# A change to a kernel

A Trainium2 kernel in raw Bass. Each change is traced through the code before it is run; then its result is given, and at the end why.

## The inputs

From the reference program:

~~~python
D_MODEL = 1024
BATCH = 1
SEQ = 512
DEPTH = 2
NORM_EPS = 1e-6
ROPE_BASE = 10000.0
RW_HEADS = 4
RW_HEAD_DIM = 64
RW_DIM = RW_HEADS * RW_HEAD_DIM
RW_DECAY_RANK = 32
RW_A_RANK = 32
RW_V_RANK = 32
RW_GATE_RANK = 64
RW_GN_EPS = 64e-5
RW_IN = 3 * RW_DIM + RW_DECAY_RANK + RW_A_RANK + RW_GATE_RANK
RET_HEADS = 4
RET_HEAD_DIM = 64
RET_DIM = RET_HEADS * RET_HEAD_DIM
RET_CHUNK = 128
RET_IN = 4 * RET_DIM
MLA_HEADS = 8
MLA_NOPE = 64
MLA_ROPE = 32
MLA_V = 64
MLA_Q_RANK = 384
MLA_KV_RANK = 256
MLA_DIM = MLA_HEADS * MLA_V
MLA_IN = MLA_Q_RANK + MLA_KV_RANK + MLA_ROPE
ATTN_BLOCK = 128
IN_DIM = RW_IN + RET_IN + MLA_IN
MIX_DIM = RW_DIM + RET_DIM + MLA_DIM
D_FF = -(-(8 * D_MODEL) // (3 * 256)) * 256
N_EVEN = (DEPTH + 1) // 2
N_ODD = DEPTH // 2
RG_WIDTH = D_MODEL
RG_HEADS = 8
RG_HEAD_DIM = RG_WIDTH // RG_HEADS
RG_CONV = 4
RG_C = 8.0
RG_CONV_LEFT = 2
SC_WIDTH = D_MODEL
SC_CONV = 3
SC_CONV_LEFT = 1
EVEN_IN = 2 * RG_WIDTH + 4 * SC_WIDTH
GLA_HEADS = 4
def setup_inputs(seed=0):
    out = dict(first_inputs(seed))
    for name, value in second_inputs(seed + 1).items():
        if name != "x":
            out[name + "_2"] = value
    return out
def setup_inputs(seed=0):
    import zlib
    import numpy as np
    out = dict(_drawn_inputs(seed))
    spreads = {}
    factors = {'rw_gn_b': 3.125,
     'rw_v0': 28.192,
     'mla_q_norm': 3.71,
     'rg_gate_b_2': 8.0,
     'rw_v1': 6.404,
     'rw_v2': 6.641}
    for name, (base, spread) in spreads.items():
        noise = np.random.default_rng([zlib.crc32(name.encode()), seed]).standard_normal(out[name].shape)
        drawn = base * np.exp(spread * noise) if base else spread * noise
        out[name] = jnp.asarray(drawn.astype(out[name].dtype))
    for name, factor in factors.items():
        out[name] = (out[name] * factor).astype(out[name].dtype)
    return out
~~~

## The kernel

This version passes the check below. Parts that the changes do not touch are left out, as marked.

~~~python
from contextlib import ExitStack
import numpy as np
import concourse.bass as bass
from concourse import mybir
ALU = mybir.AluOpType
ACT = mybir.ActivationFunctionType
F32 = mybir.dt.float32
F32R = mybir.dt.float32r
I32 = mybir.dt.int32
AX_X = mybir.AxisListType.X
P = 128
D = 1024
T = 512
NT = T // P
DT = D // P
DEPTH = 2
EPS = 1e-6
RW_H, RW_HD = 4, 64
RW_DIM = RW_H * RW_HD
# ... lines 20 to 22 left out
RW_CHUNK = 64
NC = T // RW_CHUNK
HALF_E = float(np.exp(-0.5))
RET_H = 4
MLA_H, MLA_NOPE, MLA_ROPE, MLA_V = 8, 64, 32, 64
# ... lines 28 to 57 left out
def _con(name, n):
    CON[name] = (sum(c for _, c in CON.values()), n)
_con("ident", P)
_con("ones", P)
_con("inv_freq", 2)
FIRST_CON = 2 * P + 2
for _name in ("ones64", "rot_ret", "upper", "upper_strict", "lower", "lower_strict",
              "upper_pair", "lower_pair", "causal"):
# ... lines 66 to 71 stand in the diff
NCON = sum(c for _, c in CON.values())
def constants():
    c = np.zeros((P, NCON), np.float32)
    def put(name, a):
        o, n = CON[name]
        c[:, o:o + n] = a
    i = np.arange(P)
# ... lines 79 to 89 left out
    put("rot_ret", rot)
    rot = np.zeros((P, MLA_ROPE))
    for m in range(MLA_ROPE):
        if m < 16:
            rot[MLA_NOPE + m + 16, m] = -1.0
# ... lines 95 to 100 stand in the diff
    put("lower_strict", same & (row > col))
    put("upper_pair", (row // 2 == col // 2) & (row < col))
    put("lower_pair", (row // 2 == col // 2) & (row > col))
    for b in LEVELS:
        put(f"lower_off{b}", (row // (2 * b) == col // (2 * b)) & (row // b > col // b))
    put("causal", np.where(col <= row, 0.0, NEG))
    inv = np.stack([
        np.float32(10000.0) ** (-(np.float32(2) * (i % 32).astype(np.float32)) / np.float32(64)),
# ... lines 109 to 165 left out
        return np.concatenate([cols(w, s, P) for s in starts], axis=1)
# ... lines 167 to 210 left out
    return np.concatenate([out[name].ravel() for name, _ in slab_plan()])
# ... lines 212 to 215 left out
    def put(name, v):
        o, n = PAR[name]
        a[:, o:o + n] = v.reshape(n, P).T
    for l in range(DEPTH):
        for name, src in (("attn_norm", "attn_norm"), ("mu", "rw_mu"), ("w0", "rw_w0"), ("a0", "rw_a0"),
                          ("k_k", "rw_k_k"), ("k_a", "rw_k_a"), ("r_k", "rw_r_k"), ("gn_w", "rw_gn_w"),
                          ("gn_b", "rw_gn_b"), ("q_norm", "mla_q_norm"), ("kv_norm", "mla_kv_norm"),
                          ("ffn_norm", "ffn_norm")):
# ... lines 224 to 256 left out
        self.sem, self.value = None, 0
    def up(self, sem):
        self.given[id(sem)] = self.given.get(id(sem), 0) + 1
        self.sem, self.value = sem, self.given[id(sem)]
        return sem
    def next(self, sem, n=1):
        self.seen[id(sem)] = self.seen.get(id(sem), 0) + n
        return self.seen[id(sem)]
def two_blocks(nc, x_in, pos_in, slabs_in, par_in, small_in, gates_in, con_in, out):
    with ExitStack() as ctx:
        def sb(name, shape, dt=F32):
            return ctx.enter_context(nc.sbuf_tensor(name, shape, dt))
        def sem(name):
            return ctx.enter_context(nc.semaphore(name))
# ... lines 271 to 281 left out
        con = sb("con", [P, NCON])
# ... lines 283 to 289 left out
        stat = sb("stat", [P, 4, MLA_H * NT])
# ... lines 291 to 294 left out
        decay_end = sb("decay_end", [P, 2, NC])
        gla_dec = sb("gla_dec", [P, 3, 2, NC])
        banks = [ctx.enter_context(nc.psum_tensor(f"bank{i}", [P, T], F32)) for i in range(BANKS)]
        def A(t, n=1):
            return arena[:, t:t + n, :]
        def R(t):
            return arena_split[:, t, :]
        def flat(t, n):
            return arena[:, t:t + n, :].rearrange("p a b -> p (a b)")
        def cst(name):
            o, n = CON[name]
            return con[:, o:o + n]
# ... lines 307 to 318 left out
        psum_ready, act_released, dve_released = sem("psum_ready"), sem("act_released"), sem("dve_released")
        act_done, dve_done, pool_done = sem("act_done"), sem("dve_done"), sem("pool_done")
# ... lines 321 to 352 left out
        values_ready = sem("values_ready")
        r_decayed, k_decayed, k_carried = sem("r_decayed"), sem("k_decayed"), sem("k_carried")
# ... lines 355 to 362 stand in the diff
        conv_padded = sem("conv_padded")
        conv_ready = sem("conv_ready")
# ... lines 365 to 379 left out
        plan = slab_plan()
        slab_index = {name: n for n, (name, _) in enumerate(plan)}
        split_slabs = [name for name, _ in plan if is_split(name)]
        split_index = {name: n for n, name in enumerate(split_slabs)}
        HN_HIGH, HN_LOW = 31, 39
# ... lines 385 to 391 stand in the diff
        book = {}
        order = []
# ... lines 394 to 411 left out
        def finished(key):
            return book[key][0] + 1
        def bank(key):
            return banks[book[key][0] % BANKS]
        def taken(key):
            _, who, count = book[key]
            return released[who], count
        block = ctx.enter_context(nc.Block())
        @block.tensor
        def _(pe):
            cnt = Count()
            def group(key, owner):
                n = len(order)
                if n >= BANKS:
                    _, who, count = book[order[n - BANKS]]
                    pe.wait_ge(released[who], count)
                owned[owner].append(key)
                book[key] = (n, owner, len(owned[owner]))
                order.append(key)
                return banks[n % BANKS]
# ... lines 432 to 517 left out
            def mla(l):
# ... lines 519 to 540 left out
                for u in range(len(units) + 3):
# ... lines 542 to 556 left out
                    if 0 <= u - 3 < len(units):
# ... lines 558 to 560 left out
                        if w == 0:
                            pe.wait_ge(*taken(("vt", l, NT - 1)))
# ... lines 563 to 580 left out
                             [A(2)[0:32, 0, :]])
            def retention(l):
# ... lines 583 to 606 stand in the diff
                    gemm(("rss", l, hp), "act", rows, [cst("ones64")], [A(41 + hp)[:, 0, :]])
            def rwkv(l):
                pe.wait_ge(bonus_product_ready, cnt.next(bonus_product_ready))
                for hp in range(2):
                    gemm(("bonus", l, hp), "dve", rows, [cst("ones64")], [A(37 + hp)[:, 0, :]])
                pe.wait_ge(scan_inputs_ready, cnt.next(scan_inputs_ready))
                pe.wait_ge(values_ready, cnt.next(values_ready))
                for n, src in enumerate((14, 33, 35, 27)):
                    if src == 27:
                        pe.wait_ge(k_carried, cnt.next(k_carried))
                    for hp in range(2):
                        b = group(("tok", l, n, hp), "act")
                        for j in range(NT):
                            mm = pe.transpose(b[:, j * P:(j + 1) * P], A(src + hp)[:, 0, j * P:(j + 1) * P],
# ... lines 621 to 641 stand in the diff
                    for n, b in enumerate(LEVELS):
                        pe.wait_ge(lower_off_ready, cnt.next(lower_off_ready))
                        for e in range(2):
                            if n:
                                pe.wait_ge(*taken(("Xt", l, hp, n - 1, e)))
                            else:
                                pe.wait_ge(inverse_ready, cnt.next(inverse_ready))
                            bk = group(("T1", l, hp, n, e), "act")
                            for j in range(NT):
                                js = slice(j * P, (j + 1) * P)
                                mm = pe.matmul(bk[:, js], Lo[:, e, js], Xt[:, e, js], start=(j == 0), stop=(j == 3))
                            mm.then_inc(psum_ready, 1)
                        for e in range(2):
# ... lines 655 to 657 left out
                            bk = group(("Xt", l, hp, n, e), "dve")
                            for j in range(NT):
                                js = slice(j * P, (j + 1) * P)
                                mm = pe.matmul(bk[:, js], X[:, e, js], T1[:, e, js], start=(j == 0), stop=(j == 3))
                            mm.then_inc(psum_ready, 1)
                            if n < len(LEVELS) - 1:
                                bk = group(("X", l, hp, n, e), "dve")
                                for j in range(NT):
                                    js = slice(j * P, (j + 1) * P)
                                    mm = pe.matmul(bk[:, js], T1[:, e, js], X[:, e, js], start=(j == 0), stop=(j == 3))
                                mm.then_inc(psum_ready, 1)
                    for e in range(2):
                        pe.wait_ge(*taken(("Xt", l, hp, len(LEVELS) - 1, e)))
                    bk = group(("MV", l, hp), "act")
                    pe.wait_ge(*taken(("tok", l, 0, 1)))
                    for j in range(NT):
                        for e in range(2):
                            js = slice(j * P, (j + 1) * P)
                            c0 = j * P + e * 64
# ... lines 677 to 688 stand in the diff
                    for j in range(NT):
                        for e in range(2):
                            js = slice(j * P, (j + 1) * P)
                            c0 = j * P + e * 64
                            mm = pe.matmul(bk[:, c0:c0 + 64], Xt[:, e, js], A(35 + hp)[:, 0, c0:c0 + 64],
# ... lines 694 to 744 stand in the diff
                for hp in range(2):
                    pe.wait_ge(y_squares_ready, cnt.next(y_squares_ready))
                    gemm(("yvar", l, hp), "act", rows, [cst("ones64")], [A(51 + hp)[:, 0, :]])
            pe.wait_ge(ones_loaded, 16)
            for l in range(DEPTH):
# ... lines 750 to 776 left out
                for m in range(DT // 2):
                    w = out_weights(m)
                    bk = group(("o", l, m), "dve")
# ... lines 780 to 797 left out
                            split_gemm(("up", l, 0), "dve", split_tiles(both, DT * P, DT), fn_parts, parts_step)
# ... lines 799 to 883 left out
            def gla_scores(hd):
                pe.wait_ge(gla_inputs_ready, cnt.next(gla_inputs_ready))
                for d in range(2):
                    b = group(("gs", hd, d), "dve")
                    for j in range(NT):
                        js = slice(j * P, (j + 1) * P)
                        mm = pe.matmul(b[:, js], gla_t(hd, d, 2)[:, js], gla_t(hd, d, 1)[:, js], start=(j == 0), stop=(j == NT - 1))
                    mm.then_inc(psum_ready, 1)
                for d in range(2):
                    b = group(("gkt", hd, d), "act")
                    for j in range(NT):
                        js = slice(j * P, (j + 1) * P)
                        mm = pe.transpose(b[:, js], gla_t(hd, d, 0)[:, js], cst("ident"))
# ... lines 897 to 913 stand in the diff
                    pe.wait_ge(*taken(("gkv", hd, d, GLA_PARTS[-1])))
                for eh in range(2):
                    b = group(("go", hd, eh), "act")
                    for j in range(NT):
                        js = slice(j * P, (j + 1) * P)
                        pe.matmul(b[:, js], gv(j)[:, hd * 256 + eh * P:hd * 256 + (eh + 1) * P], A(GLA_PT + hd % 2)[:, 0, js],
# ... lines 920 to 942 left out
            for m in range(DT // 2):
                w = split_tiles(split_slab(f"odd_out{m // 2}"), (m % 2) * DT * P, DT)
                bk = group(("oo", m), "act")
# ... lines 946 to 960 left out
        def _(act):
            cnt = Count()
            f = act.activation
            def copy_out(key, dst, rows=slice(0, P), n=T, scale=1.0, func=ACT.Copy):
                act.wait_ge(psum_ready, finished(key))
                b = bank(key)
                f(dst, b[rows, 0:n], func, scale=scale).then_inc(cnt.up(act_released), 1)
# ... lines 968 to 994 left out
            for l in range(DEPTH):
# ... lines 996 to 1071 left out
                for hp in range(2):
                    ins = f(A(hp)[:, 0, :], A(12 + hp)[:, 0, :], ACT.Square, scale=pr(f"k_k{l}", hp))
# ... lines 1074 to 1087 left out
                if l:
                    for hp in range(2):
                        act.wait_ge(psum_ready, finished(("vgate", l, hp)))
                        b = bank(("vgate", l, hp))
                        f(A(hp)[:, 0, :], b[:, :], ACT.Sigmoid, bias=pr(f"v0{l}", hp)).then_inc(cnt.up(act_released), 1)
                for hp in range(2):
                    act.wait_ge(psum_ready, finished(("ry", l, hp)))
                    b = bank(("ry", l, hp))
                    f(A(39 + hp)[:, 0, :], b[:, :], ACT.Copy).then_inc(cnt.up(act_done), 1)
                    f(A(41 + hp)[:, 0, :], b[:, :], ACT.Square).then_inc(cnt.up(act_released), 1)
# ... lines 1098 to 1101 left out
                for n in range(4):
                    for hp in range(2):
                        dst = A((41, 43, 45, 47)[n], 2).rearrange("p a (j d) -> p (a j) d", d=RW_DIM)
                        act.wait_ge(psum_ready, finished(("tok", l, n, hp)))
                        b = bank(("tok", l, n, hp))
                        f(dst[:, :, hp * P:(hp + 1) * P], b[:, :].rearrange("p (j d) -> p j d", d=P),
                                     ACT.Copy).then_inc(cnt.up(act_released), 1)
                for hp in range(2):
                    for e in range(2):
                        copy_out(("L", l, hp, e), A(17 + e)[:, 0, :])
                    if hp == 0:
                        act.wait_ge(mix_ret_ready, cnt.next(mix_ret_ready))
                        for i in range(2):
                            copy_out(("z", l, 2, i), A(39 + i)[:, 0, :])
                    for n in range(len(LEVELS)):
# ... lines 1117 to 1133 stand in the diff
                    f(A(51 + hp)[:, 0, :], A(49 + hp)[:, 0, :], ACT.Square).then_inc(cnt.up(y_squares_ready), 1)
                for hp in range(2):
                    deviation(("yvar", l, hp), A(51 + hp)[:, 0, :], RW_HD, 1)
                act.wait_ge(mix_rw_ready, cnt.next(mix_rw_ready))
                for k in MIX_ORDER[6:8]:
                    high(MIX_HIGH[k], A(k)[:, 0, :])
# ... lines 1140 to 1310 left out
        def _(dve):
            cnt = Count()
            tt, stt, ts, cp = dve.tensor_tensor, dve.scalar_tensor_tensor, dve.tensor_scalar, dve.tensor_copy
            MUL, ADD, SUB, MAX, MIN = ALU.mult, ALU.add, ALU.subtract, ALU.max, ALU.min
# ... lines 1315 to 1401 left out
            for l in range(DEPTH):
# ... lines 1403 to 1550 left out
                for u in range(MLA_H * NT + 3):
# ... lines 1552 to 1571 left out
                    if w >= 0:
# ... lines 1573 to 1577 left out
                        ts(A(43 + i)[:, 0, hd * 64:(hd + 1) * 64], b[:, 0:64], stat[:, 3, w:w + 1], None,
                                      MUL).then_inc(cnt.up(dve_released), 1)
                r_, k_, v_ = (lambda hp: A(10 + hp)[:, 0, :]), (lambda hp: A(12 + hp)[:, 0, :]), (
                    lambda hp: A(14 + hp)[:, 0, :])
                def removal_key():
# ... lines 1583 to 1586 left out
                    for hp in range(2):
                        invert(("kks", l, hp), 31 + hp)
                        stt(A(31 + hp)[:, 0, :], k_(hp), pr(f"k_k{l}", hp), A(31 + hp)[:, 0, :], MUL, MUL).then_inc(cnt.up(dve_done), 1)
                def keys():
                    for hp in range(2):
                        a = A(29 + hp)[:, 0, :]
                        dve.wait_ge(*taken(("z", l, 1, hp)))
                        ts(A(37 + hp)[:, 0, :], a, pr(f"k_a{l}", hp), oka[:, l, hp:hp + 1], MUL, ADD).then_inc(cnt.up(dve_done), 1)
                        dve.wait_ge(cnt.sem, cnt.value)
                        tt(k_(hp), k_(hp), A(37 + hp)[:, 0, :], MUL).then_inc(cnt.up(dve_done), 1)
                        tt(a, a, A(31 + hp)[:, 0, :], MUL).then_inc(cnt.up(dve_done), 1)
                        dve.wait_ge(cnt.sem, cnt.value)
                        stt(A(37 + hp)[:, 0, :], r_(hp), pr(f"r_k{l}", hp), k_(hp), MUL, MUL).then_inc(cnt.up(bonus_product_ready if hp else dve_done), 1)
                def decayed():
                    dve.wait_ge(decays_ready, cnt.next(decays_ready, 4))
                    for hp in range(2):
                        stt(A(33 + hp)[:, 0, :], A(31 + hp)[:, 0, :], -1.0, A(33 + hp)[:, 0, :], MUL, MUL).then_inc(cnt.up(dve_done), 1)
# ... lines 1604 to 1608 left out
                    for hp in range(2):
                        end = decay_end[:, hp, :, None].broadcast_to((P, NC, RW_CHUNK))
# ... lines 1611 to 1629 stand in the diff
                    y = A(39 + hp)[:, 0, :]
                    tt(y, y, A(hp)[:, 0, :], MUL).then_inc(cnt.up(dve_done), 1)
# ... lines 1632 to 1634 left out
                for hp in range(2):
                    dve.wait_ge(psum_ready, finished(("bonus", l, hp)))
                    b = bank(("bonus", l, hp))
                    tt(A(37 + hp)[:, 0, :], b[:, :], v_(hp), MUL).then_inc(cnt.up(dve_released), 1)
                prepare(f"out{l}_0")
                def bc(name):
                    return cst(name)[:, None, :].broadcast_to((P, NT, P))
                def four(ap):
                    return ap.rearrange("p (j t) -> p j t", t=P)
                for hp in range(2):
                    Xt, X = A(23, 2), A(21, 2)
                    for e in range(2):
                        dve.wait_ge(psum_ready, finished(("N", l, hp, e)))
                        b = bank(("N", l, hp, e))
                        tt(four(Xt[:, e, :]), four(b[:, :]), bc("upper_pair"), MUL).then_inc(cnt.up(dve_released), 1)
                        dve.wait_ge(*taken(("L", l, hp, e)))
                        tt(four(X[:, e, :]), four(A(17 + e)[:, 0, :]), bc("lower_pair"), MUL).then_inc(cnt.up(dve_done), 1)
                    dve.wait_ge(cnt.sem, cnt.value)
                    for e in range(2):
                        tt(four(X[:, e, :]), four(X[:, e, :]), bc("ident"), ADD).then_inc(cnt.up(dve_done), 1)
                        tt(four(Xt[:, e, :]), four(Xt[:, e, :]), bc("ident"), ADD).then_inc(cnt.up(inverse_ready), 1)
                    for e in range(2):
                        dve.wait_ge(psum_ready, finished(("M", l, hp, e)))
                        b = bank(("M", l, hp, e))
                        tt(four(A(51 + e)[:, 0, :]), four(b[:, :]), bc("upper_strict"), MUL).then_inc(cnt.up(dve_released), 1)
                    for n in range(len(LEVELS)):
                        for e in range(2):
                            for which, M in (("Xt", Xt), ("X", X))[:1 if n == len(LEVELS) - 1 else 2]:
                                if n:
                                    dve.wait_ge(*taken((which, l, hp, n - 1, e)))
                                dve.wait_ge(psum_ready, finished((which, l, hp, n, e)))
# ... lines 1666 to 1711 stand in the diff
                    dve.wait_ge(psum_ready, finished(("ymean", l, hp)))
                    b = bank(("ymean", l, hp))
                    y = A(49 + hp)[:, 0, :]
                    stt(y, b[:, :], -1.0 / RW_HD, y, MUL, ADD).then_inc(cnt.up(dve_released), 1)
                for hp in range(2):
                    invert(("yvar", l, hp), 51 + hp)
                    y = A(49 + hp)[:, 0, :]
                    stt(y, y, pr(f"gn_w{l}", hp), A(51 + hp)[:, 0, :], MUL, MUL).then_inc(cnt.up(dve_done), 1)
                    dve.wait_ge(cnt.sem, cnt.value)
                    stt(y, y, pr(f"gn_b{l}", hp), A(37 + hp)[:, 0, :], ADD, ADD).then_inc(cnt.up(dve_done), 1)
# ... lines 1722 to 1973 left out
        def _(pool):
            cnt = Count()
            pool.wait_ge(con_loaded, 16)
            for l in range(DEPTH):
                pool.wait_ge(krope_ready, cnt.next(krope_ready))
                pool.wait_ge(psum_ready, finished(("rv", l, 1)))
                src = A(30)[64:96]
                pool.tensor_copy(A(31, 8)[64:96], src.broadcast_to((32, 8, T))).then_inc(cnt.up(krope_spread), 1)
# ... lines 1982 to 1984 left out
                if l:
                    pool.tensor_tensor(first, first, v, ALU.subtract).then_inc(cnt.up(pool_done), 1)
                    pool.wait_ge(*taken(("vgate", l, 1)))
                    pool.wait_ge(cnt.sem, cnt.value)
                    pool.tensor_tensor(first, first, gate, ALU.mult).then_inc(cnt.up(pool_done), 1)
# ... lines 1990 to 1996 left out
                pool.tensor_tensor(A(12, 2), A(12, 2), A(35, 2), ALU.mult).then_inc(cnt.up(k_decayed), 1)
# ... lines 1998 to 2001 left out
                pool.tensor_tensor(chunked(27), chunked(12), end, ALU.mult).then_inc(cnt.up(k_carried), 1)
                pool.wait_ge(cnt.sem, cnt.value)
                for hp in range(2):
                    pool.wait_ge(*taken(("L", l, hp, 1)))
                    for n, b in enumerate(LEVELS):
                        if n:
                            pool.wait_ge(psum_ready, finished(("T1", l, hp, n - 1, 1)))
                        mask = cst(f"lower_off{b}")[:, None, :].broadcast_to((P, 2 * NT, P))
                        pool.tensor_tensor(A(19, 2).rearrange("p e (j t) -> p (e j) t", t=P),
                                                  A(17, 2).rearrange("p e (j t) -> p (e j) t", t=P), mask,
                                                  ALU.mult).then_inc(cnt.up(lower_off_ready), 1)
            total = A(8)[:, 0, :]
            for m in range(DT):
                pool.wait_ge(residual_square_ready, m + 1)
                if m:
                    pool.wait_ge(cnt.sem, cnt.value)
                    pool.tensor_tensor(total, total, A(m)[:, 0, :], ALU.add).then_inc(
# ... lines 2019 to 2024 stand in the diff
            sp.dma_start(h[:, 0:2, :], x_in[:, 0:2, :]).then_inc(x_loaded[0], 16)
            sp.dma_start(par[:, :], par_in).then_inc(par_loaded, 16)
            for n in range(1, 4):
                sp.dma_start(h[:, 2 * n:2 * n + 2, :], x_in[:, 2 * n:2 * n + 2, :]).then_inc(x_loaded[n], 16)
            sp.dma_start(con[:, 0:FIRST_CON], con_in[:, 0:FIRST_CON]).then_inc(ones_loaded, 16)
            at = 0
            for n, (name, cols) in enumerate(plan):
# ... lines 2032 to 2037 left out
                src = slabs_in[at:at + P * cols].rearrange("(p n) -> p n", p=P)
                sp.dma_start(ring[:, n % SLOTS, 0:cols], src).then_inc(slab_loaded[n % SLOTS], 16)
# ... lines 2040 to 2042 left out
                if n == 2:
                    sp.dma_start(con[:, FIRST_CON:], con_in[:, FIRST_CON:]).then_inc(con_loaded, 16)
# ... lines 2045 to 2074 left out
~~~

## The check

Each version is built for the chip and then run in the instruction-level simulator with its race detector on. The run must end, and the outputs must be finite and agree with the reference within bounds. A version can fail by a data race, a semaphore race, a deadlock, NaN or inf, wrong values, a read of memory that it has not written, or a refusal by the build. The simulator fills memory that was never written with NaN and refuses most reads of bytes that still belong to an earlier tile. The race detector takes semaphore waits and drains, with what follows from them, as order. Queue order serves between TensorE's matmuls and transposes, except in the row-tile case below; on another engine it does not order a compute instruction's write after an earlier compute instruction's read, whatever the distance. It also counts as data races, when nothing orders them, two engines on one PSUM bank and 32-partition quadrant, reads included; two matmuls from different row tiles of one tiling mode into one bank and quadrant; and two Pool instructions in which different Q7 cores both read or both write the same 16 partitions, the cores being counted from each operand's start partition. A wait on an engine's compute instruction covers its earlier compute instructions. Most reads of SBUF or PSUM bytes last written under another tensor's name are refused, padding included.

## Change 1, to the kernel above

~~~diff
--- before.py
+++ after.py
@@ -66,6 +66,7 @@
     _con(_name, P)
 for _b in LEVELS:
     _con(f"lower_off{_b}", P)
+_con("ident_heads", RW_HD)
 _con("rot_mla", MLA_ROPE)
 _con("decay", RET_H * T)
 _con("carry", T)
@@ -95,6 +96,7 @@
         else:
             rot[MLA_NOPE + m - 16, m] = 1.0
     put("rot_mla", rot)
+    put("ident_heads", np.eye(P)[:, :RW_HD] + np.eye(P)[:, RW_HD:])
     put("upper", same & (row <= col))
     put("upper_strict", same & (row < col))
     put("lower", same & (row >= col))
@@ -355,8 +357,10 @@
         bonus_product_ready = sem("bonus_product_ready")
         lower_off_ready = sem("lower_off_ready")
         inverse_ready = sem("inverse_ready")
-        state_input_ready = sem("state_input_ready")
+        end_diagonal_ready = sem("end_diagonal_ready")
+        transition_ready = sem("transition_ready")
         state_ready = sem("state_ready")
+        outputs_ready = sem("outputs_ready")
         y_squares_ready = sem("y_squares_ready")
         mix_rw_ready = sem("mix_rw_ready")
         silu_used = sem("silu_used")
@@ -385,7 +389,7 @@
         FN_HIGH, FN_LOW = list(range(37, 45)), [10, 11, 12, 30, 45, 46, 47, 48]
         HN_HIGHS, HN_LOWS = list(range(HN_HIGH, HN_HIGH + DT)), list(range(HN_LOW, HN_LOW + DT))
         MIX_ORDER = (4, 5, 6, 7, 2, 3, 0, 1)
-        MIX_HIGH = {4: 33, 5: 34, 6: 35, 7: 36, 2: 31, 3: 32, 0: 25, 1: 26}
+        MIX_HIGH = {4: 33, 5: 34, 6: 35, 7: 36, 2: 45, 3: 46, 0: 25, 1: 26}
         EVEN_ORDER = (8, 9, 10, 11, 12, 13, 14, 0, 1, 2, 3, 4, 5, 6, 15, 7)
         FF_HIGH, FF_LOW = list(range(13, 24)), list(range(24, 30)) + [4, 5, 6, 7, 52]
         slab_group = {}
@@ -583,24 +587,24 @@
                 for hp in range(2):
                     if hp == 0:
                         pe.wait_ge(ret_rope_ready, cnt.next(ret_rope_ready))
-                    for e in range(2):
-                        r = slice(64 * e, 64 * e + 64)
-                        for j in range(NT):
+                    for j in range(NT):
+                        for e in range(2):
+                            r = slice(64 * e, 64 * e + 64)
                             gemm(("rs", l, 2 * hp + e, j), "dve", rows, [A(19 + hp)[r, 0, j * P:(j + 1) * P]],
                                  [A(17 + hp)[r, 0, j * P:T]], N=T - j * P)
                 for hp in range(2):
                     b = group(("ry", l, hp), "act")
-                    for e in range(2):
-                        off = 0
-                        for j in range(NT):
+                    off = 0
+                    for j in range(NT):
+                        n = T - j * P
+                        for e in range(2):
                             hd = 2 * hp + e
                             pe.wait_ge(*taken(("rs", l, hd, j)))
-                            n = T - j * P
                             pt = flat(43 + 5 * hp, 5)[:, e * 1280 + off:e * 1280 + off + n]
                             mm = pe.matmul(b[64 * e:64 * e + 64, j * P:T],
                                            flat(21, 2)[:, j * RW_DIM + hd * 64:j * RW_DIM + (hd + 1) * 64], pt,
                                            start=(j == 0), stop=(j == NT - 1))
-                            off += n
+                        off += n
                     mm.then_inc(psum_ready, 1)
                 for hp in range(2):
                     pe.wait_ge(*taken(("ry", l, hp)))
@@ -621,21 +625,21 @@
                                               cst("ident"))
                         mm.then_inc(psum_ready, 1)
                 Af, Bf, Kf, Rf = 33, 29, 12, 10
-                def gram(key, owner, left, right, hp, e):
-                    b = group(key, owner)
-                    r = slice(64 * e, 64 * e + 64)
+                def gram(name, owner, left, right, hp):
+                    pair_of = [group((name, l, hp, e), owner) for e in range(2)]
                     for j in range(NT):
-                        mm = pe.matmul(b[:, j * P:(j + 1) * P], A(left + hp)[r, 0, j * P:(j + 1) * P],
-                                       A(right + hp)[r, 0, j * P:(j + 1) * P], start=(j == 0), stop=(j == NT - 1))
-                    mm.then_inc(psum_ready, 1)
+                        for e, b in enumerate(pair_of):
+                            r = slice(64 * e, 64 * e + 64)
+                            mm = pe.matmul(b[:, j * P:(j + 1) * P], A(left + hp)[r, 0, j * P:(j + 1) * P],
+                                           A(right + hp)[r, 0, j * P:(j + 1) * P], start=(j == 0), stop=(j == NT - 1))
+                            if j == NT - 1:
+                                mm.then_inc(psum_ready, 1)
                 def tokm(t, j, hd):
                     return flat(t, 2)[:, j * RW_DIM + hd * 64:j * RW_DIM + (hd + 1) * 64]
                 for hp in range(2):
-                    for e in range(2):
-                        gram(("L", l, hp, e), "act", Af, Bf, hp, e)
-                        gram(("N", l, hp, e), "dve", Bf, Af, hp, e)
-                    for e in range(2):
-                        gram(("M", l, hp, e), "dve", Kf, Af, hp, e)
+                    gram("L", "act", Af, Bf, hp)
+                    gram("N", "dve", Bf, Af, hp)
+                    gram("M", "dve", Kf, Af, hp)
                     if hp == 0:
                         low_rank(l, 2, slice(64, 128))
                     Xt, X, Lo, T1 = A(23, 2), A(21, 2), A(19, 2), A(49, 2)
@@ -677,12 +681,13 @@
                             mm = pe.matmul(bk[:, c0:c0 + 64], A(51 + e)[:, 0, js], tokm(41, j, 2 * hp + e),
                                            start=(j == 0 and e == 0), stop=(j == 3 and e == 1))
                     mm.then_inc(psum_ready, 1)
-                    bk = group(("WT", l, hp), "act")
-                    for e in range(2):
-                        for j in range(NT):
+                    bk = group(("W", l, hp), "act")
+                    for j in range(NT):
+                        for e in range(2):
                             js = slice(j * P, (j + 1) * P)
-                            mm = pe.matmul(bk[64 * e:64 * e + 64, js], tokm(43, j, 2 * hp + e), Xt[:, e, js],
-                                           start=(j == 0), stop=(j == 3))
+                            c0 = j * P + e * 64
+                            mm = pe.matmul(bk[:, c0:c0 + 64], Xt[:, e, js], tokm(43, j, 2 * hp + e),
+                                           start=(j == 0 and e == 0), stop=(j == 3 and e == 1))
                     mm.then_inc(psum_ready, 1)
                     pe.wait_ge(*taken(("MV", l, hp)))
                     bk = group(("U", l, hp), "act")
@@ -694,51 +699,76 @@
                                            start=(j == 0 and e == 0), stop=(j == 3 and e == 1))
                     mm.then_inc(psum_ready, 1)
                 state = flat(14, 3)
-                own = [(name, left, hp, e) for hp in range(2) for e in range(2) for name, left in (("RB", Bf), ("RK", Kf))]
-                def own_scores(n):
-                    name, left, hp, e = own[n]
-                    gram((name, l, hp, e), "dve", left, Rf, hp, e)
-                for c in range(NC):
-                    j, r = c // 2, slice(64 * (c % 2), 64 * (c % 2) + 64)
-                    cs = slice(c * 64, (c + 1) * 64)
-                    if c:
-                        pe.wait_ge(state_ready, cnt.next(state_ready))
+                def chunk_products(name, owner, terms):
+                    ways = [group((name, l, n), owner) for n in range(2)]
+                    for c0 in range(0, NC - 1, 2):
+                        j = c0 // 2
+                        for hp in range(2):
+                            o = j * P + hp * 64
+                            for n, (left, right) in enumerate(terms):
+                                for e in range(2):
+                                    hd = 2 * hp + e
+                                    for c in range(c0, min(c0 + 2, NC - 1)):
+                                        r = slice(64 * (c % 2), 64 * (c % 2) + 64)
+                                        mm = pe.matmul(ways[c % 2][64 * e:64 * e + 64, o:o + 64], tokm(left, j, hd)[r],
+                                                       tokm(right, j, hd)[r], start=(c < 2 and hp == 0 and n == 0),
+                                                       stop=(c + 2 >= NC - 1 and hp == 1 and n == len(terms) - 1))
+                    mm.then_inc(psum_ready, 2)
+                def own_scores(name, left, hp):
+                    gram(name, "dve", left, Rf, hp)
+                def read_keys(hp):
+                    bk = group(("read", l, hp), "dve")
+                    for e in range(2):
+                        pe.wait_ge(*taken(("RB", l, hp, e)))
+                    for j in range(NT):
+                        js = slice(j * P, (j + 1) * P)
                         for e in range(2):
-                            bk = group(("sa", l, c, e), "dve")
+                            mm = pe.matmul(bk[64 * e:64 * e + 64, js], tokm(25, j, 2 * hp + e), A(17 + 2 * hp + e)[:, 0, js],
+                                           start=(j == 0), stop=(j == NT - 1))
+                    mm.then_inc(psum_ready, 1)
+                outputs_of = []
+                def own_outputs(hp):
+                    bk = group(("y", l, hp), "act")
+                    outputs_of.append(bk)
+                    for e in range(2):
+                        pe.wait_ge(*taken(("RK", l, hp, e)))
+                    for j in range(NT):
+                        js = slice(j * P, (j + 1) * P)
+                        for src, scores in ((31, 17), (41, 21)):
+                            for e in range(2):
+                                mm = pe.matmul(bk[64 * e:64 * e + 64, js], tokm(src, j, 2 * hp + e),
+                                               A(scores + 2 * hp + e)[:, 0, js], start=(j == 0 and src == 31), stop=False)
+                    mm.then_inc(psum_ready, 1)
+                pe.wait_ge(*taken(("U", l, 1)))
+                chunk_products("G", "dve", ((25, 45),))
+                chunk_products("Nc", "act", ((45, 31), (47, 41)))
+                for hp in range(2):
+                    own_scores("RB", Bf, hp)
+                fillers = {1: lambda: own_scores("RK", Kf, 0), 2: lambda: own_scores("RK", Kf, 1), 3: lambda: read_keys(0),
+                           4: lambda: read_keys(1), 5: lambda: own_outputs(0), 6: lambda: own_outputs(1)}
+                pe.wait_ge(transition_ready, cnt.next(transition_ready))
+                for c in range(1, NC - 1):
+                    pe.wait_ge(state_ready, cnt.next(state_ready))
+                    bk = group(("st", l, c), "dve")
+                    for hp in range(2):
+                        o = hp * 64
+                        for e in range(2):
                             er = slice(64 * e, 64 * e + 64)
-                            for hp in range(2):
-                                mm = pe.matmul(bk[r, hp * 64:(hp + 1) * 64], A(25 + hp)[er, 0, cs],
-                                               state[er, c * P + hp * 64:c * P + (hp + 1) * 64],
-                                               start=(hp == 0), stop=(hp == 1))
-                            mm.then_inc(psum_ready, 1)
-                        own_scores(c)
-                    pe.wait_ge(state_input_ready, cnt.next(state_input_ready))
-                    if c < NC - 1:
-                        bk = group(("st", l, c), "dve")
+                            mm = pe.matmul(bk[er, o:o + 64], A(49 + c % 2)[er, 0, c // 2 * P + o:c // 2 * P + o + 64],
+                                           state[er, c * P + o:c * P + o + 64], start=(hp == 0), stop=(hp == 1))
+                    mm.then_inc(psum_ready, 1)
+                    fillers[c]()
+                for hp in range(2):
+                    pe.wait_ge(*taken(("read", l, hp)))
+                pe.wait_ge(state_ready, cnt.next(state_ready))
+                for hp, bk in enumerate(outputs_of):
+                    for c in range(1, NC):
+                        cs = slice(c * 64, (c + 1) * 64)
                         for e in range(2):
-                            for hp in range(2):
-                                hd = 2 * hp + e
-                                o = bk[64 * e:64 * e + 64, hp * 64:(hp + 1) * 64]
-                                mm = pe.matmul(o, tokm(45, j, hd)[r], tokm(27, j, hd)[r], start=(hp == 0), stop=False)
-                                mm = pe.matmul(o, tokm(47, j, hd)[r], tokm(41, j, hd)[r], start=False, stop=(hp == 1))
-                        mm.then_inc(psum_ready, 1)
-                    if c == 0:
-                        own_scores(0)
-                for hp in range(2):
-                    bk = group(("y", l, hp), "act")
-                    for e in range(2):
-                        er, hd = slice(64 * e, 64 * e + 64), 2 * hp + e
-                        pe.wait_ge(*taken(("RB", l, hp, e)))
-                        pe.wait_ge(*taken(("RK", l, hp, e)))
-                        for j in range(NT):
-                            js = slice(j * P, (j + 1) * P)
-                            pe.matmul(bk[er, js], tokm(27, j, hd), A(17 + 2 * hp + e)[:, 0, js], start=(j == 0), stop=False)
-                            pe.matmul(bk[er, js], tokm(41, j, hd), A(21 + 2 * hp + e)[:, 0, js], start=False, stop=False)
-                        for c in range(1, NC):
-                            cs = slice(c * 64, (c + 1) * 64)
+                            er = slice(64 * e, 64 * e + 64)
                             mm = pe.matmul(bk[er, cs], state[er, c * P + hp * 64:c * P + (hp + 1) * 64],
                                            A(Rf + hp)[er, 0, cs], start=False, stop=(c == NC - 1))
-                    mm.then_inc(psum_ready, 1)
+                    mm.then_inc(outputs_ready, 1)
                 for hp in range(2):
                     pe.wait_ge(*taken(("y", l, hp)))
                     gemm(("ymean", l, hp), "dve", rows, [cst("ones64")], [A(49 + hp)[:, 0, :]])
@@ -897,17 +927,19 @@
                     mm.then_inc(psum_ready, 1)
                 if hd >= 2:
                     gla_squares(hd - 2)
+                for d in range(2):
+                    pe.wait_ge(*taken(("gkt", hd, d)))
                 for steps in GLA_PARTS:
-                    for d in range(2):
-                        pe.wait_ge(*taken(("gkt", hd, d)))
-                        b = group(("gkv", hd, d, steps), "dve")
-                        for i, step in enumerate(steps):
+                    ways = [group(("gkv", hd, d, steps), "dve") for d in range(2)]
+                    for i, step in enumerate(steps):
+                        for d, b in enumerate(ways):
                             c = step if d == 0 else NC - 1 - step
                             j, r = c // 2, slice(64 * (c % 2), 64 * (c % 2) + 64)
                             mm = pe.matmul(b[:, i * 256:(i + 1) * 256], A(GLA_KT + d)[r, 0, j * P:(j + 1) * P],
                                            gv(j)[r, hd * 256:(hd + 1) * 256], start=(i == 0),
                                            stop=(i == len(steps) - 1))
-                        mm.then_inc(psum_ready, 1)
+                            if i == len(steps) - 1:
+                                mm.then_inc(psum_ready, 1)
             def gla_outputs(hd):
                 pe.wait_ge(gla_pt_ready, cnt.next(gla_pt_ready))
                 for d in range(2):
@@ -1117,17 +1149,19 @@
                         for e in range(2):
                             copy_out(("T1", l, hp, n, e), A(49 + e)[:, 0, :])
                     copy_out(("MV", l, hp), A(35 + hp)[:, 0, :])
-                    copy_out(("WT", l, hp), A(25 + hp)[:, 0, :])
-                    act.wait_ge(psum_ready, finished(("U", l, hp)))
-                    b = bank(("U", l, hp))
-                    dst = A(31, 2).rearrange("p a (j d) -> p (a j) d", d=RW_DIM)
-                    f(dst[:, :, hp * P:(hp + 1) * P], b[:, :].rearrange("p (j d) -> p j d", d=P), ACT.Copy).then_inc(cnt.up(act_released), 1)
+                    for name, to in (("W", 25), ("U", 31)):
+                        act.wait_ge(psum_ready, finished((name, l, hp)))
+                        b = bank((name, l, hp))
+                        dst = A(to, 2).rearrange("p a (j d) -> p (a j) d", d=RW_DIM)
+                        f(dst[:, :, hp * P:(hp + 1) * P], b[:, :].rearrange("p (j d) -> p j d", d=P), ACT.Copy).then_inc(cnt.up(act_released), 1)
+                for n in range(2):
+                    copy_out(("Nc", l, n), A(27 + n)[:, 0, 0:(4 - n) * P], n=(4 - n) * P)
                 for k in MIX_ORDER[0:4]:
                     high(MIX_HIGH[k], A(k)[:, 0, :])
-                act.wait_ge(*taken(("sa", l, NC - 1, 1)))
                 for k in MIX_ORDER[4:6]:
                     high(MIX_HIGH[k], A(k)[:, 0, :])
                 for hp in range(2):
+                    act.wait_ge(outputs_ready, cnt.next(outputs_ready))
                     copy_out(("y", l, hp), A(49 + hp)[:, 0, :])
                 for hp in range(2):
                     act.wait_ge(*taken(("ymean", l, hp)))
@@ -1611,19 +1645,20 @@
                         chunked = lambda t: A(t + hp)[:, 0, :].rearrange("p (c t) -> p c t", t=RW_CHUNK)
                         tt(chunked(35), chunked(29), end, MUL).then_inc(cnt.up(scan_inputs_ready if hp else dve_done), 1)
                 o, _ = CON["decay"]
-                for hd in range(RET_H):
+                for hp in range(2):
                     off = 0
                     for j in range(NT):
                         n = T - j * P
-                        dve.wait_ge(psum_ready, finished(("rs", l, hd, j)))
-                        b = bank(("rs", l, hd, j))
-                        dst = flat(43 + 5 * (hd // 2), 5)[:, (hd % 2) * 1280 + off:(hd % 2) * 1280 + off + n]
-                        tt(dst, b[:, 0:n], con[:, o + hd * T:o + hd * T + n], MUL).then_inc(cnt.up(dve_released), 1)
+                        for hd in (2 * hp, 2 * hp + 1):
+                            dve.wait_ge(psum_ready, finished(("rs", l, hd, j)))
+                            b = bank(("rs", l, hd, j))
+                            dst = flat(43 + 5 * hp, 5)[:, (hd % 2) * 1280 + off:(hd % 2) * 1280 + off + n]
+                            tt(dst, b[:, 0:n], con[:, o + hd * T:o + hd * T + n], MUL).then_inc(cnt.up(dve_released), 1)
                         off += n
-                    if hd == 1:
+                        if hp == 1 and j == 1:
+                            keys()
+                    if hp == 0:
                         removal_key()
-                    if hd == 2:
-                        keys()
                 decayed()
                 for hp in range(2):
                     invert(("rss", l, hp), hp)
@@ -1666,46 +1701,40 @@
                                 b = bank((which, l, hp, n, e))
                                 tt(M[:, e, :], M[:, e, :], b[:, :], ADD).then_inc(cnt.up(dve_released), 1)
                 state = flat(14, 3)
-                U = A(31, 2).rearrange("p a (j d) -> p (a j) d", d=RW_DIM)
-                SA = A(27, 2).rearrange("p a (j d) -> p (a j) d", d=RW_DIM)
-                dve.wait_ge(*taken(("U", l, 1)))
-                def own_scores(n):
-                    hp, e, name, to = n // 4, n // 2 % 2, ("RB", "RK")[n % 2], (17, 21)[n % 2]
-                    dve.wait_ge(psum_ready, finished((name, l, hp, e)))
-                    b = bank((name, l, hp, e))
-                    tt(four(A(to + 2 * hp + e)[:, 0, :]), four(b[:, :]), bc("upper"), MUL).then_inc(cnt.up(dve_released), 1)
-                for c in range(NC):
-                    j, r = c // 2, slice(64 * (c % 2), 64 * (c % 2) + 64)
-                    if c:
-                        for e in range(2):
-                            dve.wait_ge(psum_ready, finished(("sa", l, c, e)))
-                            b = bank(("sa", l, c, e))
-                            by_pair = lambda x: x[r, j, :].rearrange("p (a e d) -> p a e d", a=2, e=2)[:, :, e, :]
-                            tt(by_pair(SA), b[r, 0:P].rearrange("p (a d) -> p a d", a=2), by_pair(U), ADD).then_inc(cnt.up(dve_released), 1)
-                        dve.wait_ge(cnt.sem, cnt.value)
-                        cp(stat[:, 0, 0:1], stat[:, 1, 0:1]).then_inc(cnt.up(state_input_ready), 1)
-                        own_scores(c)
-                    else:
-                        cp(SA[r, j, :], U[r, j, :]).then_inc(cnt.up(state_input_ready), 1)
-                    if c < NC - 1:
-                        dve.wait_ge(psum_ready, finished(("st", l, c)))
-                        b = bank(("st", l, c))
-                        new = state[:, (c + 1) * P:(c + 2) * P]
-                        if c:
-                            old = state[:, c * P:(c + 1) * P]
-                            for hp in range(2):
-                                hs = slice(hp * 64, hp * 64 + 64)
-                                ins = stt(new[:, hs], old[:, hs], decay_end[:, hp, c:c + 1], b[:, hs], MUL, ADD)
-                                if hp:
-                                    ins.then_inc(cnt.up(dve_released), 1)
-                                else:
-                                    ins.then_inc(cnt.up(dve_done), 1)
-                        else:
-                            cp(new, b[:, 0:P]).then_inc(cnt.up(dve_released), 1)
-                        dve.wait_ge(cnt.sem, cnt.value)
-                        cp(stat[:, 0, 0:1], stat[:, 1, 0:1]).then_inc(cnt.up(state_ready), 1)
-                        if c == 0:
-                            own_scores(0)
+                dve.wait_ge(end_diagonal_ready, cnt.next(end_diagonal_ready))
+                for n in range(2):
+                    dve.wait_ge(psum_ready, finished(("G", l, 1)))
+                    width = (NC - 1 + 1 - n) // 2 * P
+                    tt(A(49 + n)[:, 0, 0:width], bank(("G", l, n))[:, 0:width], A(51 + n)[:, 0, 0:width],
+                       ADD).then_inc(cnt.up(dve_released), 1)
+                dve.wait_ge(cnt.sem, cnt.value)
+                cp(stat[:, 0, 0:1], stat[:, 1, 0:1]).then_inc(cnt.up(transition_ready), 1)
+                def own_scores(name, hp):
+                    to = {"RB": 17, "RK": 21}[name]
+                    for e in range(2):
+                        dve.wait_ge(psum_ready, finished((name, l, hp, e)))
+                        b = bank((name, l, hp, e))
+                        tt(four(A(to + 2 * hp + e)[:, 0, :]), four(b[:, :]), bc("upper"), MUL).then_inc(cnt.up(dve_released), 1)
+                def read_keys(hp):
+                    dve.wait_ge(psum_ready, finished(("read", l, hp)))
+                    r = A(10 + hp)[:, 0, :]
+                    tt(r, r, bank(("read", l, hp))[:, :], ADD).then_inc(cnt.up(dve_released), 1)
+                fillers = {1: lambda: own_scores("RK", 0), 2: lambda: own_scores("RK", 1), 3: lambda: read_keys(0),
+                           4: lambda: read_keys(1)}
+                for n in range(2):
+                    dve.wait_ge(*taken(("Nc", l, n)))
+                cp(state[:, P:2 * P], A(27)[:, 0, 0:P]).then_inc(cnt.up(state_ready), 1)
+                for hp in range(2):
+                    own_scores("RB", hp)
+                for c in range(1, NC - 1):
+                    dve.wait_ge(psum_ready, finished(("st", l, c)))
+                    new = state[:, (c + 1) * P:(c + 2) * P]
+                    tt(new, bank(("st", l, c))[:, 0:P], A(27 + c % 2)[:, 0, c // 2 * P:(c // 2 + 1) * P],
+                       ADD).then_inc(cnt.up(dve_released), 1)
+                    dve.wait_ge(cnt.sem, cnt.value)
+                    cp(stat[:, 0, 0:1], stat[:, 1, 0:1]).then_inc(cnt.up(state_ready), 1)
+                    if c in fillers:
+                        fillers[c]()
                 for k in MIX_ORDER[0:6]:
                     low(k, A(k)[:, 0, :], MIX_HIGH[k])
                 for hp in range(2):
@@ -2019,6 +2048,12 @@
                         cnt.up(odd_squares_summed if m == DT - 1 else pool_done), 1)
                 else:
                     pool.tensor_copy(total, A(m)[:, 0, :]).then_inc(cnt.up(pool_done), 1)
+                pool.wait_ge(psum_ready, finished(("MV", l, 1)))
+                for n in range(2):
+                    diagonal = A(51 + n)[:, 0, :].rearrange("p (j a d) -> p j a d", a=2, d=RW_HD)
+                    eye = cst("ident_heads")[:, None, None, :].broadcast_to((P, NT, 2, RW_HD))
+                    ends = decay_end[:, :, n::2].rearrange("p a j -> p j a")[:, :, :, None].broadcast_to((P, NT, 2, RW_HD))
+                    pool.tensor_tensor(diagonal, eye, ends, ALU.mult).then_inc(cnt.up(end_diagonal_ready if n else pool_done), 1)
         @block.sync
         def _(sp):
             cnt = Count()
~~~

### Trace

**Step 1. Hunks in order.**
- Constants: adds `ident_heads`, 64 columns; `con` grows by 256 bytes per partition.
- Semaphores: `state_input_ready` goes; `end_diagonal_ready`, `transition_ready`, `outputs_ready` come.
- `MIX_HIGH`: k 2 and 3 move from tiles 31, 32 to 45, 46.
- PE `rs` and `ry`: loops swapped to j outside, e inside.
- PE `gram`: now both e at once, two banks; the L, N, M order changes.
- PE `WT` becomes token-major `W`.
- PE scan rewritten: `G`, `Nc`, `RB`, `RK`, `read`, `y`, and `st` for c 1..6.
- PE `gkv`: d inside i, two banks.
- ACT: `W` and `U` copied token-major to 25 and 31, `Nc` to 27 and 28, a wait on `outputs_ready`.
- DVE `rs` order changed, `keys()` moved.
- DVE scan rewritten, with a wait on `end_diagonal_ready`.
- Pool: six lines that build the end diagonals in tiles 51, 52.

**Step 2. Constant.** `np.eye(P)[:, :RW_HD] + np.eye(P)[:, RW_HD:]` has shape [128, 64] and `_con("ident_heads", RW_HD)` reserves 64 columns. It is registered after `FIRST_CON`, so the `con_loaded` DMA carries it, and Pool starts with `pool.wait_ge(con_loaded, 16)`. The growth is small and the total cannot be formed from the printed lines.

**Step 3. Retention order.** Do PE and DVE still visit the `rs` groups alike? PE takes hp, j, e: (0,0),(1,0),(0,1),(1,1), and so on. DVE takes hp, j, then hd in `(2 * hp, 2 * hp + 1)`, which is the same order. `off` advances once per j on both sides: 0, 512, 896, 1152. `keys()` ran after 12 groups before (hd 0, 1, 2) and now runs after 8 + 4 = 12. Consecutive `rs` keys have different banks. In `ry` the two e write different column tiles of one bank with K = 128, so there is no row tile split; `start=(j == 0)` clears each half's own quadrants once. These match.

**Step 4. `gram`.** e = 0 reads partitions 0-63 and e = 1 reads 64-127, which are different row tiles. Do they meet in one bank? `pair_of` holds two groups, so two banks. Each e increments `psum_ready` on its last matmul, e = 0 first, and the Trainium skill's TensorE page says matmuls complete in program order. The counts agree with `finished`.

**Step 5. `W` and `U`.** `W[:, c0:c0+64]` takes `Xt[:, e, js]` (K = 128) with `tokm(43, ...)`; start falls only on the first of eight disjoint blocks, so the later ones find cleared bits. ACT lays it into 25, 26 by the same rearrangement as `U`, and `tokm(25, j, hd)` reads that layout. ACT waits for `W` then `U`, which is also their PE order.

**Step 6. `G` and `Nc`.** c runs over 0..6. Way 0 gets c = 0, 2, 4, 6 and way 1 gets c = 1, 3, 5. Row tile c % 2 always goes to way c % 2, so no bank sees both row tiles. The first start on each way and e falls at hp = 0, n = 0, and nothing later clears those bits. The last matmul adds 2 to `psum_ready`, covering both keys. The widths read are 512 and 384, exactly the columns written: `(4-n)*P` on ACT, `(NC-1+1-n)//2*P` = 4P, 3P on DVE. PE first waits on `taken(("U", l, 1))`, whose ACT release covers the earlier `W` copies.

**Step 7. Tile reuse.** Does ACT's `high` into 45, 46 overtake readers of tile 45? `G` and `Nc` read it, and ACT has already waited for `Nc`, which follows `G` on PE. Tiles 31, 32 stay intact for `own_outputs`, so the `MIX_HIGH` move fits.

**Step 8. Who signals `end_diagonal_ready`?** DVE in layer l executes `dve.wait_ge(end_diagonal_ready, cnt.next(end_diagonal_ready))`, for value 1 when l = 0. The only increment is in the Pool block, `.then_inc(cnt.up(end_diagonal_ready if n else pool_done), 1)`. Where does that line stand? The new lines follow
`else:` / `pool.tensor_copy(total, A(m)[:, 0, :])`
and `pool.wait_ge(psum_ready, finished(("MV", l, 1)))` is indented at the level of that `if m:` / `else:`. That is the body of `for m in range(DT):`. This loop stands at the level of `total = A(8)[:, 0, :]`, after `for l in range(DEPTH):` has ended. So the diagonals are not built in the layer loop at all: they are issued eight times after both layers, with l left at 1.

**Step 9. The machine in layer 0.** Pool at l = 0 issues `k_carried`, then the `lower_off` products for hp 0 and 1, then goes to l = 1. There it waits on `krope_ready` for its second value, and `pool.wait_ge(psum_ready, finished(("rv", l, 1)))` for ("rv", 1, 1), a PE group of layer 1. To reach the first diagonal it must pass that, all of l = 1, and `residual_square_ready` >= 1.

PE at l = 0 issues `G`, `Nc` and the four `RB` groups. Those are eight groups after `U`, and banks from before are released by ACT and DVE work that is already possible. It then meets `pe.wait_ge(transition_ready, cnt.next(transition_ready))`, value 1. `transition_ready` is raised by DVE only after the two `tt` lines that follow its wait on `end_diagonal_ready`.

The cycle is closed: DVE waits for Pool's diagonal, Pool waits for PE's ("rv", 1, 1), and PE waits for DVE's `transition_ready`. ACT finishes the `Nc` copies and stops on `outputs_ready`, which PE raises later still. No other printed line increments `end_diagonal_ready`, and the semaphore is new, so left-out unchanged lines cannot do it.

**Step 10. Could something else come first?** Is the Pool operand shape refused by the build? `diagonal` is [P, 4, 2, 64]; `eye` and `ends` broadcast to the same shape; each is a partition plus three dims, all in SBUF. `decay_end[:, :, n::2]` gives 4 entries for n = 0 and for n = 1. `l` is bound after the loop and `book` holds ("MV", 1, 1), so tracing does not fail. As to races, the work reached before the stop was closed in steps 3 to 7.

**Step 11. Remaining places.** In `gkv` each d has its own bank, but within one d's bank the row half r would change with the step if a part mixed odd and even steps, and PE waits for nothing between steps. How the parts in `GLA_PARTS` split steps is left out. This code lies after the layers and is never reached. The `st` loop, with fillers 1..6, pairs one `state_ready` per chunk with one PE wait: 1 + 6 raised, 6 + 1 waited.

**Step 12. Forecast.** The certain fault is the misplaced Pool block: in layer 0 DVE waits for an increment that Pool issues only after both layers. It holds on every schedule, and nothing printed fails before it. The run should stop with DVE on `end_diagonal_ready`, PE on `transition_ready` and Pool in layer 1.

Verdict before the run: it deadlocks (chance of passing: 2 in 100).

### Result

The version deadlocked.

~~~text
DeadlockException: Deadlock detected!
simulate(): machine quiescent with 5 timeline(s) still parked — deadlock:
  Core 0: DVE waits for PL, PL waits for DVE.
  Core 0: DVE is stuck at I-14251 (EventSemaphore, just before kernel.py:1708): end_diagonal_ready (Sem161) is 0 and must be >= 1. PL I-17239 (TensorTensor, kernel.py:2056) would add 1, but comes 24 instructions after I-17197, where PL is stuck; 7 more instructions would add to it.
  Core 0: PL is stuck at I-17197 (EventSemaphore, just before kernel.py:2010): krope_ready (Sem144) is 1 and must be >= 2. DVE I-14865 (TensorTensor, kernel.py:1514) would add 1, but comes 320 instructions after I-14251, where DVE is stuck.
  Core 0: SP is stuck at I-17328 (DMACopy, kernel.py:2074): slab_split (Sem112) is 13 and must be >= 14. DVE I-14351 (TensorTensor, kernel.py:1389) would add 1, but comes 52 instructions after I-14251, where DVE is stuck; 141 more instructions would add to it.
  Core 0: PE is stuck at I-1911 (EventSemaphore, just before kernel.py:757): transition_ready (Sem162) is 0 and must be >= 1. DVE I-14256 (TensorCopy, kernel.py:1711) would add 1, but comes 3 instructions after I-14251, where DVE is stuck; 1 more instruction would add to it.
  Core 0: ACT is stuck at I-11649 (EventSemaphore, just before kernel.py:999): outputs_ready (Sem164) is 0 and must be >= 1. PE I-2042 (Matmult, kernel.py:769) would add 1, but comes 114 instructions after I-1911, where PE is stuck; 3 more instructions would add to it.
~~~

## Trying a fix

Steps 8 and 9 found this: end_diagonal_ready is 0 where DVE needs 1, and its producer at kernel.py:2056 lies 24 instructions behind Pool's krope_ready wait (1, needs 2). The six Pool lines belong inside the layer loop, after the lower_off products.

~~~diff
--- before.py
+++ after.py
@@ -2040,4 +2040,10 @@
                                                   A(17, 2).rearrange("p e (j t) -> p (e j) t", t=P), mask,
                                                   ALU.mult).then_inc(cnt.up(lower_off_ready), 1)
+                pool.wait_ge(psum_ready, finished(("MV", l, 1)))
+                for n in range(2):
+                    diagonal = A(51 + n)[:, 0, :].rearrange("p (j a d) -> p j a d", a=2, d=RW_HD)
+                    eye = cst("ident_heads")[:, None, None, :].broadcast_to((P, NT, 2, RW_HD))
+                    ends = decay_end[:, :, n::2].rearrange("p a j -> p j a")[:, :, :, None].broadcast_to((P, NT, 2, RW_HD))
+                    pool.tensor_tensor(diagonal, eye, ends, ALU.mult).then_inc(cnt.up(end_diagonal_ready if n else pool_done), 1)
             total = A(8)[:, 0, :]
             for m in range(DT):
@@ -2049,10 +2055,4 @@
                 else:
                     pool.tensor_copy(total, A(m)[:, 0, :]).then_inc(cnt.up(pool_done), 1)
-                pool.wait_ge(psum_ready, finished(("MV", l, 1)))
-                for n in range(2):
-                    diagonal = A(51 + n)[:, 0, :].rearrange("p (j a d) -> p j a d", a=2, d=RW_HD)
-                    eye = cst("ident_heads")[:, None, None, :].broadcast_to((P, NT, 2, RW_HD))
-                    ends = decay_end[:, :, n::2].rearrange("p a j -> p j a")[:, :, :, None].broadcast_to((P, NT, 2, RW_HD))
-                    pool.tensor_tensor(diagonal, eye, ends, ALU.mult).then_inc(cnt.up(end_diagonal_ready if n else pool_done), 1)
         @block.sync
         def _(sp):
~~~

Pool now raises end_diagonal_ready once per layer, matching one DVE wait per layer. PE reaches MV of pair 1 without that signal, and MV is the last reader of tiles 51 and 52 before the diagonals overwrite them. The products and the release order agree on recounting. The hidden risk is the never-run scan and code after it, such as a left-out reader of tile 26, 45 or 46; it weighs moderately. Chance of passing: 82 in 100.

The patched version failed with a data race.

~~~text
RaceCondition: Single-core race (core 0)
WRITE(arena_split_51) without proper synchronization with prior op READ(arena_split_51) which is PE instruction #1606, but this WRITE is only synchronized with PE instructions through #1591.
Prior Instruction I-2249 :  PE Matmult out=[dt.float32@bank6_set:[[512, 128], [1, 512]]] in=[dt.float32r@arena_split_51_set+23040:[[27136, 128], [1, 512]], dt.float32r@ring_low_set+256:[[4096, 128], [1, 128]]] start_tensor_calc=False stop_tensor_calc=False tile_size=(128, 128) tile_position=(0, 0) 
[cut]
~~~

### A second try, on top of the first

The deadlock is gone, and a data race that it hid now shows. PE #1606 (I-2249) reads offset 23040 in rows of 27136: with 512 words per tile that is tile 45 of 53. The write is ordered only after PE #1591; the message is cut before it names its instruction. The change moved `MIX_HIGH` k = 2 to 45 and k = 3 to 46, but `FN_LOW` holds both. Likely the FFN parts are written as each "o" group lands, while later "o" groups still read the mixed parts. Tiles 31, 32 are in neither `FN_HIGH` nor `FN_LOW`. They hold U until `own_outputs` has read it, so a repair that gives them back has to write them later. Moving ACT's k = 2, 3 writes behind both `outputs_ready` waits supplies that; editing `FN_LOW` would rest on left-out uses.

~~~diff
--- before.py
+++ after.py
@@ -390,5 +390,5 @@
         HN_HIGHS, HN_LOWS = list(range(HN_HIGH, HN_HIGH + DT)), list(range(HN_LOW, HN_LOW + DT))
         MIX_ORDER = (4, 5, 6, 7, 2, 3, 0, 1)
-        MIX_HIGH = {4: 33, 5: 34, 6: 35, 7: 36, 2: 45, 3: 46, 0: 25, 1: 26}
+        MIX_HIGH = {4: 33, 5: 34, 6: 35, 7: 36, 2: 31, 3: 32, 0: 25, 1: 26}
         EVEN_ORDER = (8, 9, 10, 11, 12, 13, 14, 0, 1, 2, 3, 4, 5, 6, 15, 7)
         FF_HIGH, FF_LOW = list(range(13, 24)), list(range(24, 30)) + [4, 5, 6, 7, 52]
@@ -1159,9 +1159,9 @@
                 for k in MIX_ORDER[0:4]:
                     high(MIX_HIGH[k], A(k)[:, 0, :])
+                for hp in range(2):
+                    act.wait_ge(outputs_ready, cnt.next(outputs_ready))
+                    copy_out(("y", l, hp), A(49 + hp)[:, 0, :])
                 for k in MIX_ORDER[4:6]:
                     high(MIX_HIGH[k], A(k)[:, 0, :])
-                for hp in range(2):
-                    act.wait_ge(outputs_ready, cnt.next(outputs_ready))
-                    copy_out(("y", l, hp), A(49 + hp)[:, 0, :])
                 for hp in range(2):
                     act.wait_ge(*taken(("ymean", l, hp)))
~~~

Tiles 45 and 46 are free again before the FFN parts use them. The waits on `outputs_ready` cover every PE read of U in 31 and 32. DVE may wait longer for the high parts, but ACT waits only on PE to reach them, and PE needs of DVE only work that stands ahead of its `low` calls, so no cycle forms, and the order of the `high` calls is unchanged. Values and the rewritten `gkv` part have not yet been seen to run, which leaves some risk. Chance of passing: 85 in 100.

The patched version passed the check.

The run confirms both repairs together on the checked input; it was not run on a chip. The second patch cures the race by giving tiles 31, 32 back and writing them after U is read. It gives up the change's early placement of ACT's k = 2, 3 writes, which now follow the y copies. That the racing write is an FFN part, and that the read belongs to an "o" group, was a guess at left-out lines.

## Why change 1 failed

An engine runs its stream in order, so an increment placed behind a wait that needs it never comes; code and message both show it. Before the change, DVE's scan waited directly on no semaphore that Pool raises, and the Pool increments that PE's printed lines wait for, `values_ready`, `k_carried` and `lower_off_ready`, stand inside the layer loop. The message counts 1 + 7 = 8 increments, one for each m of `DT` = 8, where two (one per layer) are wanted. A chip would hang too, because the waits are in the program; not run there.

The second fault has its own rule: a tile may move to a new number only if every later writer of that number is ordered after its last reader, not only if its earlier readers are done. The race message shows a PE read of tile 45 with a later write not ordered behind it. Before the change the mixed high parts stood in 31, 32, outside `FN_HIGH` and `FN_LOW`, which kept the two sets apart without a wait.

The trace in hindsight. Right forecast and right cause of the deadlock; step 8 decided it.

Step 9 names the blocking link wrongly: "Pool waits for PE's ("rv", 1, 1)". Pool stops one wait earlier, on `krope_ready` at 1 of 2, which DVE raises, so the cycle is DVE and Pool alone and PE merely waits behind it.

Step 7 closes too soon with "so the `MIX_HIGH` move fits": it tested the readers before the write, but `FN_LOW` also holds 45 and 46. The first try's run showed a race on tile 45, so step 12's one fault was hiding another.

The runs settle that the build accepts the Pool operands of step 10. The `gkv` doubt of step 11 was not reached in the failing run; the patched version passed with that code unchanged.

To carry over. When a change adds a producer to an engine's stream, check by indentation which loop holds it, and count its increments per layer against the consumer's waits. Then list every wait ahead of the first increment and ask whether any needs the waiting engine. When a change moves data to another tile, look up that tile in every list of tiles, for later writers as well as earlier readers.
